# A change to a kernel

A Trainium2 kernel in raw Bass. Each change is traced through the code before it is run; then its result is given, and at the end why.

## The inputs

From the reference program:

~~~python
D_MODEL = 1024
BATCH = 1
SEQ = 256
DEPTH = 1
DEC_BATCH = 8
DEC_SEQ = 4
PAST_LEN = 1024
PAGE_SIZE = 128
CONV_CH = D_MODEL // 2
CONV_K = 3
N_HEADS = 8
N_KV_HEADS = 2
GROUP = N_HEADS // N_KV_HEADS
HEAD_DIM = 64
CMP_STRIDE = 16
CMP_LEN = 2 * CMP_STRIDE
CMP_HIDDEN = 2 * HEAD_DIM
SEL_BLOCK = 64
SEL_TOPN = 16
WINDOW = 512
BAND_BLOCK = 128
Q_BLOCK = 128
ROPE_THETA = 10000.0
PEER_HEADS = 8
PEER_NKEYS = 128
PEER_EXPERTS = PEER_NKEYS * PEER_NKEYS
PEER_QDIM = 256
PEER_HALF = PEER_QDIM // 2
PEER_TOPK = 16
PEER_BLOCK = 128
RMS_EPS = 1e-6
NEG = -1e30
FORCE_BONUS = 1e4
Q_W = N_HEADS * HEAD_DIM
KV_W = N_KV_HEADS * HEAD_DIM
IN_SIZES = (CONV_CH, CONV_CH, CONV_CH, Q_W, KV_W, KV_W, KV_W, KV_W, KV_W, KV_W, 3 * N_HEADS, 2 * D_MODEL)
IN_WIDTH = sum(IN_SIZES)
kernel_name = 'hybrid_shortconv_nsa_peer_step'
~~~

The reference program's inputs, by name, type and shape:

~~~text
x_prompt: float32 [1, 256, 1024]
x_sample: float32 [8, 4, 1024]
cache_cmp_k: float32 [1, 80, 128, 2, 64]
cache_cmp_v: float32 [1, 80, 128, 2, 64]
cache_slc_k: float32 [1, 80, 128, 2, 64]
cache_slc_v: float32 [1, 80, 128, 2, 64]
cache_win_k: float32 [1, 8, 512, 2, 64]
cache_win_v: float32 [1, 8, 512, 2, 64]
state_conv: float32 [1, 8, 2, 512]
page_table: int32 [8, 8]
norm_mix: float32 [1, 1024]
w_in: float32 [1, 1024, 4888]
conv_w: float32 [1, 3, 512]
cmp_pos_k: float32 [1, 32, 64]
cmp_w1_k: float32 [1, 32, 64, 128]
cmp_b1_k: float32 [1, 128]
cmp_w2_k: float32 [1, 128, 64]
cmp_pos_v: float32 [1, 32, 64]
cmp_w1_v: float32 [1, 32, 64, 128]
cmp_b1_v: float32 [1, 128]
cmp_w2_v: float32 [1, 128, 64]
q_norm: float32 [1, 64]
k_norm_cmp: float32 [1, 64]
k_norm_slc: float32 [1, 64]
k_norm_win: float32 [1, 64]
w_out_conv: float32 [1, 512, 1024]
w_out_nsa: float32 [1, 512, 1024]
w_o: float32 [1, 1024, 1024]
norm_ffn: float32 [1, 1024]
peer_wq: float32 [1, 1024, 2048]
peer_sub_keys: float32 [1, 8, 2, 128, 128]
peer_u: float32 [1, 16384, 1024]
peer_v: float32 [1, 16384, 1024]
~~~

## The kernel

This version passes the check below. Parts that the changes do not touch are left out, as marked.

~~~python
from contextlib import ExitStack
import numpy as np
import concourse.bass as bass
from concourse import mybir
D = 1024
SEQ = 256
NB = 8
NQ = 4
PAST = 1024
PAGE = 128
NPOOL = 80
NH, NG, R = 8, 2, 4
# ... lines 13 to 17 left out
PH, PK, PTOP = 8, 128, 16
EPS = 1e-6
NEG = -1e30
P = 128
NS = NB * NQ
NT = SEQ + NS
KC = D // P
TILES = [(0, P), (P, P), (2 * P, NS)]
QKV = 12 * HD + 4 * NG * HD + 3 * NH
PIECES = [(0, 512), (512, 512), (1024, QKV - 1024)]
PAGES = PAST // PAGE
SETB = 4
# ... lines 30 to 37 stand in the diff
I32 = mybir.dt.int32
U32 = mybir.dt.uint32
# ... lines 40 to 43 left out
W_TOK, W_CONV, W_MG, W_YC, W_YN, W_O, W_Q, W_U, W_V, W_END = 0, 12, 24, 40, 44, 48, 56, 72, 200, 328
def columns(parts):
    at, out = 0, {}
# ... lines 47 to 56 left out
AR, USED = columns([("a", 10752), ("b", 6984), ("qnT", 1024), ("qrT", 1024), ("qbn", 256), ("qbr", 256), ("ksT", NT),
                    ("kwT", NT), ("z", 4 * NT), ("oT", 4 * NT), ("up", 4 * 258), ("us", 4 * NB * 6), ("vnew", 768),
                    ("kcT", 4 * P + 16), ("vc", 9 * P), ("sec", 256), ("hid", 256), ("kcn", 5 * P),
                    ("vset", 6144), ("kring", 1536), ("xcp", 512), ("rr", 2 * NT)])
# ... lines 61 to 76 stand in the diff
            return ctx.enter_context(nc.sbuf_tensor(name, shape, dt))
        def sem(name):
            return ctx.enter_context(nc.semaphore(name))
        ps = ctx.enter_context(nc.psum_tensor("ps", [P, 8, 512], F32))
        aux = sb("aux", [P, AUX])
# ... lines 82 to 92 stand in the diff
        rg = aux[:, STATS + 96 + 9 * NH:STATS + 102 + 9 * NH]
        bias = aux[:, STATS + 102 + 9 * NH:STATS + 104 + 9 * NH]
        def C(name, n=P):
            a, b = CONST[name]
            return cst[0:n, a:b]
        def M(name):
            a, b = SMALL[name]
            return sml[:, a:b]
        def ar(name, lo=0, n=None):
            a, b = AR[name]
            return arena[:, a + lo:(b if n is None else a + lo + n)]
        def rt(name):
            a, b = RT[name]
            return arena[:, UP0 + a:UP0 + b]
        def over(x, axis, n):
            y = x.unsqueeze(axis)
            shape = list(y.shape)
            shape[axis] = n
            return y.broadcast_to(shape)
# ... lines 112 to 118 stand in the diff
        tmpq = ar("b", 3 * QKV + 1536, 768)
        xsq = ar("b", 0, KC * NT).rearrange("p (k n) -> p k n", k=KC)
        xsq2 = ar("vset", 0, KC * NT).rearrange("p (k n) -> p k n", k=KC)
# ... lines 122 to 131 left out
        qbn = ar("qbn").rearrange("p (b m) -> p b m", b=NB)
        qbr = ar("qbr").rearrange("p (b m) -> p b m", b=NB)
# ... lines 134 to 136 left out
        up = ar("up").rearrange("p (k n) -> p k n", k=4)
# ... lines 138 to 141 left out
        sec, hid = ar("sec"), ar("hid")
# ... lines 143 to 147 left out
        S = Sems()
        ring_in = [sem(f"ring_in{i}") for i in range(RING)]
        def link_on(eng, s):
            count = [0]
            def link(ins):
                count[0] += 1
                ins.then_inc(s, 1)
                eng.wait_ge(s, count[0])
# ... lines 156 to 158 left out
        def load_chunks(eng, i):
# ... lines 160 to 162 left out
            for j in range(16):
                page = eng.value_load(ptab[0:1, 16 * t + j:16 * t + j + 1], min_val=0, max_val=NPOOL - 1)
                eng.dma_start(xc[:, i % 3, j, :, :, :].rearrange("p k g c -> p (k g c)"),
                              A["cache_cmp_" + "kv"[v]][bass.ds(page, 1)].rearrange("o p c -> (o p) c")).then_inc(S[f"xc_in{i % 6}"], 16)
        def load_keys(eng, b, h):
# ... lines 168 to 174 left out
            if h == 2:
                eng.dma_start(kplaces[b % 4][2], A["cache_win_kT"][b]).then_inc(S[f"k_in{b % 4}_2"], 16)
                return
            for p in range(4):
                at = b * PAGES + 4 * h + p
# ... lines 180 to 191 stand in the diff
        @block.sync
        def _(sp):
# ... lines 194 to 202 stand in the diff
                    sp.dma_start(ring[:, i % RING, 0:2 * w], A[f"wtok{i // 4}"][i % 4]).then_inc(ring_in[i % RING], 16)
                    return
                src = A["wT"][i - W_CONV] if i < W_YC else A["wout"][i - W_YC]
                sp.dma_start(ring[:, i % RING, :], src).then_inc(ring_in[i % RING], 16)
            for i in range(W_CONV):
                load(i)
                if i == RING - 1:
                    sp.dma_start(ar("a", 0, 4096), A["w1"]).then_inc(S["w1_in"], 16)
                    sp.wait_ge(S["ptab_in"], 16)
# ... lines 212 to 215 left out
            for i in range(W_CONV, W_U):
# ... lines 217 to 228 left out
                if i == W_YN - 1:
                    sp.dma_start(xT[:, :, :], A["xT"]).then_inc(S["x_again"], 16)
                    for b in range(4, NB):
                        load_keys(sp, b, 1)
# ... lines 233 to 258 stand in the diff
                for b4 in range(SETB):
                    b = SETB * s + b4
                    for p in range(PAGES):
                        page = pool.value_load(ptab[0:1, b * PAGES + p:b * PAGES + p + 1], min_val=0, max_val=NPOOL - 1)
                        pool.dma_start(vset[s][:, (b4 * 8 + p) * P:(b4 * 8 + p + 1) * P],
                                       A["cache_slc_v"][bass.ds(page, 1)].rearrange("o p c -> (o p) c")).then_inc(S[f"v_in{s}"], 16)
                    pool.dma_start(vset[s][:, 4096 + b4 * 512:4096 + (b4 + 1) * 512].rearrange("p (t c) -> p t c", t=4),
                                   A["cache_win_v"][b].rearrange("(t p) c -> p t c", p=P)).then_inc(S[f"v_in{s}"], 16)
# ... lines 267 to 274 left out
            pool.wait_ge(S["comp_mm"], 10)
            load_values(1)
# ... lines 277 to 292 stand in the diff
            act.dma_start(sml[:, :], A["smalls"]).then_inc(S["smalls_in"], 16)
            for i in range(4):
                act.wait_ge(S[f"x_in{i}"], 16)
                act.activation(xsq[:, 2 * i:2 * i + 2, :], xT[:, 2 * i:2 * i + 2, :], ACT.Square).then_inc(S["x_squared"], 1)
            act.wait_ge(S["x_var"], 1)
            act.activation(rr[:, 1, :], rr[:, 0, :], ACT.Sqrt).then_inc(S["x_std"], 1)
            act.wait_ge(S["ptab_in"], 16)
            load_chunks(act, 2)
            for p, (c0, w) in enumerate(PIECES):
                act.wait_ge(S["slots_used"], 4 * (p + 1))
                for t, (n0, n) in enumerate(TILES):
                    act.activation(ptok[0:n, t, c0:c0 + w], ps[0:n, 3 * (p % 2) + t, 0:w], ACT.Copy).then_inc(S["tok_copied"], 1)
# ... lines 305 to 309 left out
            for t, (n0, n) in enumerate(TILES):
# ... lines 311 to 319 left out
                for v, src in enumerate([qr[0:n, 640:768], ptok[0:n, t, C_VS + P:C_VS + 2 * P]]):
                    done = S[["k_rows_out", "rows_out"][v]]
                    if t < 2:
                        act.dma_start(O[["kw", "vw"][v]][n0:n0 + n, :], src).then_inc(done, 16)
# ... lines 324 to 326 left out
                if t < 2:
                    act.activation(qnT[:, :, n0:n0 + n], ps[:, 0, :].rearrange("p (r n) -> p r n", r=R), ACT.Copy)
                    act.activation(qrT[:, :, n0:n0 + n], ps[:, 1, :].rearrange("p (r n) -> p r n", r=R), ACT.Copy)
                    for v in range(2):
                        for g in range(NG):
                            for s2 in range(2):
                                act.activation(xcp[64 * s2:64 * s2 + 64, v, :, g, 8 * t:8 * t + 8],
# ... lines 334 to 340 stand in the diff
                                act.activation(
                                    q[64 * g:64 * g + 64, :, 16 * g:16 * g + 16].rearrange("p b (q r) -> p b q r", r=R)[:, :, :, r],
                                    ps[64 * g:64 * g + 64, i, r * P:r * P + NS].rearrange("p (b q) -> p b q", b=NB), ACT.Copy)
                act.activation(ksT[:, n0:n0 + n], ps[:, 2, 0:n], ACT.Copy)
                act.activation(kwT[:, n0:n0 + n], ps[:, 2, P:P + n], ACT.Copy).then_inc(S["qT_copied"], 1)
            copy_cc(3)
            for t, (n0, n) in enumerate(TILES):
                act.activation(sg[0:n, t, :], ptok[0:n, t, C_NG:C_NG + 24], ACT.Exp, scale=-1.0).then_inc(S["gate_exp"], 1)
            act.wait_ge(S["u_ready"], 4)
            cstate = O["cstate"].rearrange("p (k n) -> p k n", k=4)
            act.dma_start(cstate[:, :, 0:2], up[:, :, 256:258]).then_inc(S["conv_out"], 16)
# ... lines 352 to 412 left out
            def copy_weights(s):
                act.wait_ge(S["sp_turned"], s + 1)
                act.activation(pT[:, 0:1024], ps[:, 0:2, :].rearrange("p b c -> p (b c)"), ACT.Copy).then_inc(S["spT_act"], 1)
# ... lines 416 to 424 left out
            copy_weights(0)
            sample_exps(1)
# ... lines 427 to 495 stand in the diff
            def mean_square(rr):
                dve.tensor_scalar(rr[:, 0, :], ps[:, 0, 0:NT], 1.0 / D, EPS, ALU.mult, ALU.add).then_inc(S["x_var"], 1)
            def scaled(out, k, gain, rr):
# ... lines 499 to 503 left out
            mean_square(rr)
            dve.wait_ge(S["x_std"], 1)
# ... lines 506 to 512 stand in the diff
                dve.wait_ge(S["tok_copied"], 3 + t + 1)
# ... lines 514 to 519 left out
                dve.tensor_scalar(st[0:n, 0:12], st[0:n, 0:12], 1.0 / HD, EPS, ALU.mult, ALU.add).then_inc(S["qk_var"], 1)
# ... lines 521 to 525 left out
                q3, t3 = heads(qn[0:n, :]), heads(tmpq[0:n, :])
# ... lines 527 to 683 left out
            for m in range(KC):
                y_product(W_YN, m)
                if m:
                    dve.wait_ge(S["merged"], m)
# ... lines 688 to 721 stand in the diff
                        for i in range(groups):
# ... lines 723 to 740 left out
                t3 = tv.rearrange("p (h k) -> p h k", h=PH)
                link(dve.tensor_copy(z8[:, 0:8], t3[:, :, 0]))
                dve.tensor_tensor(t3, t3, over(z8[:, 0:8], 2, PTOP), ALU.subtract).then_inc(S["top_shift"], 1)
# ... lines 744 to 749 left out
                for c in range(2):
                    place = abf[:, c * P:(c + 1) * P].rearrange("p (h k) -> p h k", h=PH)
                    link(dve.tensor_tensor(eq.rearrange("p (k a) -> p k a", a=PTOP), over(abf[:, c * P:(c + 1) * P], 2, PTOP),
# ... lines 753 to 758 stand in the diff
                dve.tensor_tensor(gi[:, 0:P].rearrange("p (h k) -> p h k", h=PH), t3, over(z8[:, 8:16], 2, PTOP), ALU.mult).then_inc(S["routed"], 1)
            dve.wait_ge(S["route_turned"], 1)
            last = dve.tensor_copy(aux[:, LISTS:HOT].rearrange("p (i n) -> p i n", i=3), ps[:, 5:8, 0:NT])
# ... lines 762 to 846 stand in the diff
                slot_ready(pe, i)
                for k in range(n):
                    last = pe.matmul(ps[:, bank, 0:NT], ring[:, i % RING, at + k * P:at + (k + 1) * P], rhs[:, k, :],
                                     start=(k == 0), stop=(k == n - 1))
                return last
# ... lines 852 to 958 left out
            for u in range(4):
                qt, g = u // 2, u % 2
                nk = P * (qt + 1)
                lane, n0 = slice(64 * g, 64 * g + 64), qt * P
# ... lines 963 to 1002 left out
            def score(s):
# ... lines 1004 to 1006 left out
                for b4 in range(SETB):
                    b = SETB * s + b4
                    rows = slice(32 * b4, 32 * b4 + 32)
# ... lines 1010 to 1074 left out
            pe.wait_ge(S["yc_used"], KC)
            for m in range(KC):
# ... lines 1077 to 1079 left out
                last.then_inc(S["slots_used" if m % 2 else "y_even"], 1)
            pe.wait_ge(S["merged"], KC)
            for m in range(KC):
                if m >= 2:
                    pe.wait_ge(S["x1_ready"], m - 1)
                project(W_O + m, 2 + m % 2, mg).then_inc(S["slots_used"], 1)
# ... lines 1086 to 1114 stand in the diff
                if t == 2:
                    pe.wait_ge(S["pk_copied"], 1)
                for i in range(16):
# ... lines 1118 to 1178 stand in the diff
    def put(name, x):
        a, b = CONST[name]
# ... lines 1181 to 1186 left out
    for t, (n0, n) in enumerate(TILES):
# ... lines 1188 to 1190 left out
    put("iota", np.tile(np.arange(P, dtype=f), (P, 1)))
# ... lines 1192 to 1220 left out
def kernel(x_prompt, x_sample, cache_cmp_k, cache_cmp_v, cache_slc_k, cache_slc_v, cache_win_k, cache_win_v, state_conv,
# ... lines 1222 to 1229 left out
    cut = np.cumsum([0, 512, 512, 512, 512, P, P, P, P, P, P, 24, 2048])
    cb, cc, ch, q, kc, vc, ks, vs, kw, vw, ng, mg = (w[:, cut[i]:cut[i + 1]] for i in range(12))
    q = q.reshape(D, NG, R, HD).transpose(0, 2, 1, 3).reshape(D, 512)
    tok = np.concatenate([q, ks, kw, kc, vc, vs, vw, ng], 1)
# ... lines 1234 to 1268 left out
    arrays, A, O = {}, {}, {}
    for name, v in feed.items():
        v = np.ascontiguousarray(v)
        arrays["in_" + name] = v
        A[name] = nc.dram_tensor("in_" + name, v.shape, mybir.dt.from_np(v.dtype), kind="ExternalInput").ap()
    shapes = {"yT": (P, KC, NT), "kc": (NT, P), "vc": (NT, P), "ks": (NT, P), "vs": (NT, P), "kw": (SEQ, P), "vw": (SEQ, P),
              "wk": (NB, WINDOW, P), "wv": (NB, WINDOW, P), "cstate": (P, 4 * 18)}
    for name, shape in shapes.items():
        O[name] = nc.dram_tensor("out_" + name, shape, F32, kind="ExternalOutput").ap()
# ... lines 1278 to 1289 left out
~~~

## The check

Each version is built for the chip and then run in the instruction-level simulator with its race detector on. The run must end, and the outputs must be finite and agree with the reference within bounds. A version can fail by a data race, a semaphore race, a deadlock, NaN or inf, wrong values, a read of memory that it has not written, or a refusal by the build. The simulator fills memory that was never written with NaN and refuses most reads of bytes that still belong to an earlier tile. The race detector takes semaphore waits and drains, with what follows from them, as order. Queue order serves between TensorE's matmuls and transposes, except in the row-tile case below; on another engine it does not order a compute instruction's write after an earlier compute instruction's read, whatever the distance. It also counts as data races, when nothing orders them, two engines on one PSUM bank and 32-partition quadrant, reads included; two matmuls from different row tiles of one tiling mode into one bank and quadrant; and two Pool instructions in which different Q7 cores both read or both write the same 16 partitions, the cores being counted from each operand's start partition. A wait on an engine's compute instruction covers its earlier compute instructions. Most reads of SBUF or PSUM bytes last written under another tensor's name are refused, padding included.

## Change 1, to the kernel above

~~~diff
--- before.py
+++ after.py
@@ -30,8 +30,10 @@
 SCALE = HD ** -0.5
 RING = 4
 HALF = PK // 2
-GT = 9
-VBANK = (4, 5, 6, 7)
+GRP = 4
+GROUPS = NT // GRP
+EXP_AT, TURN_AT, ROUTE_AT = 46, 49, 51
+VBANK = ((4, 5, 6, 7), (0, 1, 2, 3))
 F32 = mybir.dt.float32
 F32R = mybir.dt.float32r
 BF16 = mybir.dt.bfloat16
@@ -61,16 +63,21 @@
 assert USED <= ARENA, (USED, ARENA)
 UP0 = HALF * NT
 RT, USED = columns([("qq", 16 * NT), ("sub", 2048), ("sp", 3 * 2048), ("lv", 256), ("li", 256), ("lf", 256),
-                    ("tv", 128), ("ti", 128), ("ab", 256), ("abf", 256), ("gi", 9 * P), ("z8", 16), ("rr", 2 * NT)])
+                    ("tv", 3 * 128), ("ti", 128), ("ab", 256), ("abf", 256), ("gi", 9 * P), ("z8", 48), ("rr", 2 * NT)])
 RT["cand"], RT["eq"] = (0, 2048), (2048, 4096)
 assert USED <= HALF * NT, USED
 STATS = NCONST + NSMALL
 LISTS, HOT = P, P + 3 * NT
-AUX = max(STATS + 96 + 9 * NH + 8, HOT + GT * (P + HALF))
+AUX = max(STATS + 96 + 9 * NH + 8, HOT + 2 * GRP * 2 * P)
 UNITS = [(t, v) for v in range(2) for t in range(5)]
 PAGED = [u for u, (t, v) in enumerate(UNITS) if t < 4]
-def staged(i):
-    return 2 * (i - W_Q)
+def w_group(j):
+    return j - ROUTE_AT
+def weighed_before(j):
+    return min(max(w_group(j) + 1, 0), GROUPS) * GRP
+def v_tile(t):
+    pp, dh = t // 2, t % 2
+    return pp // 32 * 64 + dh * 32 + pp % 32
 def program(nc, A, O):
     with ExitStack() as ctx:
         def sb(name, shape, dt=F32):
@@ -82,11 +89,16 @@
         cst, sml = aux[:, 0:NCONST], aux[:, NCONST:STATS]
         ring = sb("ring", [P, RING, 1024])
         xT = sb("xT", [P, KC, NT])
-        mov_hi, mov_lo = sb("mov_hi", [P, KC, NT], F32R), sb("mov_lo", [P, KC, NT], F32R)
-        w_hi, w_lo = sb("w_hi", [P, 2, 512], F32R), sb("w_lo", [P, 2, 512], F32R)
+        with nc.sbuf_tensor("v_even", [P, 3200], F32):
+            with nc.sbuf_tensor("h2", [P, KC, NT], F32) as h2, nc.sbuf_tensor("gap", [P, 320], F32), \
+                    nc.sbuf_tensor("act_low", [P, 2, NT], F32) as act_low:
+                pass
+        w_hi, w_lo, mov_hi, mov_lo = [None] * 2, [None] * 2, [None] * 2, [None] * 2
+        for i in range(2):
+            w_hi[i], w_lo[i] = sb(f"w_hi{i}", [P, 1024], F32R), sb(f"w_lo{i}", [P, 1024], F32R)
+            mov_hi[i], mov_lo[i] = sb(f"mov_hi{i}", [P, 2 * NT], F32R), sb(f"mov_lo{i}", [P, 2 * NT], F32R)
         ptab = sb("ptab", [1, 64], I32)
-        oh = aux[:, HOT:HOT + GT * (P + HALF)].rearrange("p (x c) -> p x c", x=GT)
-        zero16 = sb("zero16", [P, NT], BF16)
+        oh = aux[:, HOT:HOT + 2 * GRP * 2 * P].rearrange("p (i x c) -> p i x c", i=2, x=GRP)
         arena = sb("arena", [P, ARENA])
         st = aux[:, STATS:STATS + 96]
         sg = aux[:, STATS + 96:STATS + 96 + 9 * NH].rearrange("p (t c) -> p t c", t=3)
@@ -112,7 +124,8 @@
         ident = C("ident")
         rr = ar("rr").rearrange("p (i n) -> p i n", i=2)
         rr2 = rt("rr").rearrange("p (i n) -> p i n", i=2)
-        h2 = arena[:, 0:KC * NT].rearrange("p (k n) -> p k n", k=KC)
+        hg = arena[:, 0:KC * NT].rearrange("p (k n) -> p k n", k=KC)
+        rows = arena[:, :].rearrange("p (j n) -> p j n", n=NT)
         ptok = ar("b", 0, 3 * QKV).rearrange("p (t c) -> p t c", t=3)
         qn = ar("b", 3 * QKV, 768)
         qr = ar("b", 3 * QKV + 768, 768)
@@ -180,12 +193,6 @@
                 page = eng.value_load(ptab[0:1, at:at + 1], min_val=0, max_val=NPOOL - 1)
                 eng.dma_start(kplaces[b % 4][h][:, p * P:(p + 1) * P], A["cache_slc_k"][bass.ds(page, 1)].rearrange("o p c -> (o p) c"))\
                     .then_inc(S[f"k_in{b % 4}_{h}"], 16)
-        hot_first = mov_hi[:, 4:8, :].rearrange("p k n -> p (k n)").rearrange("p (x c) -> p x c", x=GT)
-        hot_second = mov_lo[:, 4:8, :].rearrange("p k n -> p (k n)").rearrange("p (x c) -> p x c", x=GT)
-        hot_eq = aux[:, HOT:HOT + GT * HALF].rearrange("p (x c) -> p x c", x=GT)
-        hot_sum = aux[:, HOT + GT * HALF:HOT + 2 * GT * HALF].rearrange("p (x c) -> p x c", x=GT)
-        route_parts = ps[:, 1:4, :].rearrange("p b c -> p (b c)")[:, 0:GT * P].rearrange("p (n j) -> p n j", n=GT)
-        gT_low = aux[:, HOT + 2 * GT * HALF:HOT + 2 * GT * HALF + NT]
         block = ctx.enter_context(nc.Block())
         def slot_ready(eng, i):
             eng.wait_ge(ring_in[i % RING], 16 * (i // RING + 1))
@@ -194,9 +201,7 @@
             for i in range(4):
                 sp.dma_start(xT[:, 2 * i:2 * i + 2, :], A["xT"][:, 2 * i:2 * i + 2, :]).then_inc(S[f"x_in{i}"], 16)
             def load(i):
-                if i >= W_Q + RING:
-                    sp.wait_ge(S["lo_ready"], 2 + staged(i - RING + 1))
-                elif i >= RING:
+                if i >= RING:
                     sp.wait_ge(S["slots_used"], i - RING + 1)
                 if i < W_CONV:
                     w = PIECES[i // 4][1]
@@ -233,26 +238,25 @@
                         load_keys(sp, b, 2)
                 if i == W_Q - 1:
                     sp.dma_start(rt("sub"), A["sub"]).then_inc(S["sub_in"], 16)
-            with sp.Fori(0, PK // RING) as it:
-                for s in range(RING):
-                    sp.wait_ge(S["lo_ready"], it * (2 * RING) + (2 + staged(W_U - RING + s + 1)))
-                    sp.dma_start(ring[:, s, :], A["uT"][bass.ds(it * RING + s, 1)].rearrange("o p c -> (o p) c")).then_inc(ring_in[s], 16)
-            with sp.Fori(0, PK // RING) as it:
-                for s in range(RING):
-                    sp.wait_ge(S["lo_ready"], it * (2 * RING) + (2 + staged(W_V - RING + s + 1)))
-                    sp.dma_start(ring[:, s, :], A["v"][bass.ds(it * RING + s, 1)].rearrange("o p c -> (o p) c")).then_inc(ring_in[s], 16)
+            for j in range(PK):
+                sp.wait_ge(S["slots_used"], W_U + j - RING + 1)
+                sp.dma_start(ring[:, j % RING, :], A["uT"][j]).then_inc(ring_in[j % RING], 16)
+            for t in range(PK):
+                if t < RING:
+                    sp.wait_ge(S["slots_used"], W_V + t - RING + 1)
+                else:
+                    sp.wait_ge(S["w_low"], t - RING + 1)
+                sp.dma_start(ring[:, t % RING, :], A["v"][v_tile(t)]).then_inc(ring_in[t % RING], 16)
             for q in range(2):
-                sp.wait_ge(S["y_ready"], 3 + q)
+                sp.wait_ge(S["y_ready"], 4 * (q + 1))
                 sp.dma_start(O["yT"][:, 4 * q:4 * q + 4, :], xT[:, 4 * q:4 * q + 4, :]).then_inc(S["y_out"], 16)
             sp.wait_ge(S["y_out"], 32)
         @block.gpsimd
         def _(pool):
-            pool.memset(ar("qbn"), 0.0).then_inc(S["u_free"], 2)
-            pool.memset(ar("qbr"), 0.0).then_inc(S["hi_used"], 2)
-            pool.memset(up[:, :, 0:2], 0.0).then_inc(S["w_free"], 1)
-            pool.memset(hid[:, 0:128], 0.0).then_inc(S["lo_used"], 2)
-            pool.memset(hid[:, 128:256], 0.0).then_inc(S["lo_ready"], 2)
-            pool.memset(zero16[:, :], 0.0).then_inc(S["zeroed"], 1)
+            pool.memset(ar("qbn"), 0.0).then_inc(S["zeroed"], 1)
+            pool.memset(ar("qbr"), 0.0).then_inc(S["zeroed"], 1)
+            pool.memset(up[:, :, 0:2], 0.0).then_inc(S["zeroed"], 1)
+            pool.memset(hid[:, :], 0.0).then_inc(S["zeroed"], 1)
             pool.dma_start(ptab[:, :], A["pages"]).then_inc(S["ptab_in"], 16)
             pool.wait_ge(S["ptab_in"], 16)
             def load_values(s):
@@ -277,16 +281,6 @@
             for b in (2, 1, 3, 4, 5, 6, 7):
                 load_keys(pool, b, 0)
             pool.wait_ge(S["win_kept"], 32)
-            def split_low(s, n, it=None, step=0):
-                at = lambda c: c if it is None else it * step + c
-                for h in range(2):
-                    pool.wait_ge(S["hi_ready"], at(n + h + 1))
-                    pool.wait_ge(S["lo_used"], at(n + h + 1))
-                    pool.tensor_tensor(w_lo[:, h, :], ring[:, s, h * 512:(h + 1) * 512], w_hi[:, h, :].bitcast(F32), ALU.subtract)\
-                        .then_inc(S["lo_ready"], 1)
-            with pool.Fori(0, (W_END - W_Q) // RING) as it:
-                for s in range(RING):
-                    split_low(s, 2 * s, it, 2 * RING)
         @block.scalar
         def _(act):
             act.dma_start(cst[:, :], A["consts"]).then_inc(S["consts_in"], 16)
@@ -334,7 +328,7 @@
                                                ps[64 * g:64 * g + 64, 2, 256 + v * P:256 + (v + 1) * P]
                                                .rearrange("p (c k s) -> p s k c", k=8, s=2)[:, s2, :, :], ACT.Copy)
                 else:
-                    act.wait_ge(S["zeroed"], 1)
+                    act.wait_ge(S["zeroed"], 4)
                     for i, q in enumerate((qbn, qbr)):
                         for g in range(NG):
                             for r in range(R):
@@ -427,69 +421,61 @@
             copy_heads(0)
             copy_weights(1)
             copy_heads(1)
-            def high_tokens(k, again=0):
-                act.wait_ge(S["h2_in"], 4 * again + k // 2 + 1)
-                act.activation(mov_hi[:, k:k + 2, :], h2[:, k:k + 2, :], ACT.Copy).then_inc(S["h2_high"], 1)
             for k in range(KC):
                 act.wait_ge(S["x1_ready"], k + 1)
                 act.activation(xsq2[:, k, :], xT[:, k, :], ACT.Square).then_inc(S["x_squared"], 1)
-                if k % 2:
-                    high_tokens(k - 1)
             act.wait_ge(S["x_var"], 2)
             act.activation(rr2[:, 1, :], rr2[:, 0, :], ACT.Sqrt).then_inc(S["x_std"], 1)
-            def split_high(i, it=None):
-                n = staged(i)
-                at = lambda c, step: c if it is None else it * step + c
-                act.wait_ge(ring_in[i % RING], at(16 * (i // RING + 1), 16))
-                for h in range(2):
-                    act.wait_ge(S["hi_used"], at(n + h + 1, 2 * RING))
-                    act.wait_ge(S["lo_ready"], at(n + h + 1, 2 * RING))
-                    act.activation(w_hi[:, h, :], ring[:, i % RING, h * 512:(h + 1) * 512], ACT.Copy).then_inc(S["hi_ready"], 1)
-            for i in range(W_Q, W_U):
-                split_high(i)
-            act.wait_ge(S["lo_used"], 2 + staged(W_U))
-            for k in range(0, KC, 2):
-                high_tokens(k, 1)
-            split_high(W_U)
             for t, (n0, n) in enumerate(TILES):
                 act.wait_ge(S["pk_mm"], t + 1)
                 b0 = 4 * ((t + 1) % 2)
                 act.activation(rt("sp")[0:n, t * 2048:(t + 1) * 2048], ps[0:n, b0:b0 + 4, :].rearrange("p b c -> p (b c)"), ACT.Copy)\
                     .then_inc(S["pk_copied"], 1)
-            def gelus(it, j0, ahead=RING):
-                for s in range(RING):
-                    if s < ahead:
-                        split_high(W_U + j0 + s + 1, it)
-                    act.wait_ge(S["lo_used"], it * (2 * RING) + (2 + staged(W_U + j0 + s + 1)))
-                    act.activation(arena[:, bass.ds((it * RING + (j0 + s)) * NT, NT)], ps[:, s % 2, 0:NT], ACT.Gelu).then_inc(S["u_free"], 1)
-            for t, (n0, n) in enumerate(TILES):
-                with act.Fori(0, 4) as it:
-                    gelus(it, 16 * t)
-                act.wait_ge(S["top_shift"], t + 1)
-                act.activation(rt("tv")[0:n, :], rt("tv")[0:n, :], ACT.Exp).then_inc(S["top_exp"], 1)
-            with act.Fori(0, 4) as it:
-                gelus(it, 48)
-            act.wait_ge(S["route_copied"], 1)
-            with act.Fori(0, HALF // RING - 1) as it:
-                gelus(it, HALF)
-            with act.Fori(0, 1) as it:
-                gelus(it, PK - RING, RING - 1)
-            act.wait_ge(S["w_free"], 1 + 32)
-            for q in range(4):
-                if q == 2:
-                    act.wait_ge(S["w_free"], 1 + 64)
-                with act.Fori(0, 8) as it:
-                    for s in range(RING):
-                        act.wait_ge(S["lo_used"], it * (2 * RING) + (2 + staged(W_V + 32 * q + s - 1)))
-                        act.activation(mov_hi[:, 2 * (s % 2):2 * (s % 2) + 2, :].rearrange("p j n -> p (j n)"),
-                                       arena[:, bass.ds((it * 8 + (HALF * (q // 2) + 2 * s)) * NT, 2 * NT)], ACT.Copy)\
-                            .then_inc(S["mov_high"], 1)
-                        split_high(W_V + 32 * q + s, it)
-                        if q < 2 and s % 2:
-                            n = 32 + 16 * q + s // 2 + 1
-                            act.wait_ge(S["route_mm"], it * 2 + n)
-                            act.wait_ge(S["w_free"], it * 2 + n)
-                            act.activation(hot_sum, route_parts[:, :, HALF:P], ACT.Copy).then_inc(S["low_copied"], 1)
+            def gelu_tile(j):
+                act.wait_ge(S["slots_used"], W_U + j + 1)
+                cut = weighed_before(j)
+                if cut:
+                    if j >= ROUTE_AT + 2:
+                        act.wait_ge(S["tile_weighed"], j - ROUTE_AT - 1)
+                    last = act.activation(act_low[:, j % 2, 0:cut], ps[:, j % 2, 0:cut], ACT.Gelu)
+                if cut < NT:
+                    last = act.activation(rows[:, j, cut:NT], ps[:, j % 2, cut:NT], ACT.Gelu)
+                last.then_inc(S["u_done"], 1)
+            def store_weights(g):
+                j, bank = ROUTE_AT + g, 2 + g % 6
+                act.wait_ge(S["route_mm"], g + 1)
+                act.activation(rows[:, j:PK, GRP * g:GRP * g + GRP], ps[:, bank, :].rearrange("p (x c) -> p c x", x=GRP)[:, j:PK, :], ACT.Copy)\
+                    .then_inc(S["stored"], 1)
+            def mov_high(pp):
+                if pp >= 2:
+                    act.wait_ge(S["lo_used"], 2 * (pp - 2) + 2)
+                    act.wait_ge(S["mov_low"], pp - 1)
+                act.activation(mov_hi[pp % 2][:, :], arena[:, 2 * pp * NT:(2 * pp + 2) * NT], ACT.Copy).then_inc(S["mov_high"], 1)
+            def w_high(t):
+                act.wait_ge(ring_in[t % RING], 16 * ((W_V + t) // RING + 1))
+                if t >= 2:
+                    act.wait_ge(S["hi_used"], t - 1)
+                    act.wait_ge(S["w_low"], t - 1)
+                act.activation(w_hi[t % 2][:, :], ring[:, t % RING, :], ACT.Copy).then_inc(S["w_high"], 1)
+            for j in range(PK):
+                if j == EXP_AT:
+                    act.wait_ge(S["top_shift"], 3)
+                    for t, (n0, n) in enumerate(TILES):
+                        act.activation(rt("tv")[0:n, t * P:(t + 1) * P], rt("tv")[0:n, t * P:(t + 1) * P], ACT.Exp).then_inc(S["top_exp"], 1)
+                if 0 <= w_group(j) < GROUPS:
+                    store_weights(w_group(j))
+                if j == PK - 1:
+                    act.wait_ge(S["direct"], GROUPS)
+                    act.wait_ge(S["tile_weighed"], 2)
+                    mov_high(0)
+                    w_high(0)
+                gelu_tile(j)
+            for t in range(1, PK):
+                if t % 2 == 0:
+                    if t == 2:
+                        act.wait_ge(S["tile_weighed"], PK - ROUTE_AT)
+                    mov_high(t // 2)
+                w_high(t)
         @block.vector
         def _(dve):
             link = link_on(dve, S["dve_order"])
@@ -506,7 +492,7 @@
             link(dve.reciprocal(rr[:, 0, :], rr[:, 1, :]))
             for k in range(KC):
                 scaled(xT, k, M("norm_mix"), rr).then_inc(S["h_ready"], 1)
-            dve.wait_ge(S["zeroed"], 1)
+            dve.wait_ge(S["zeroed"], 4)
             dve.tensor_copy(us[:, :, :, 0:2], M("state").rearrange("p (k b n) -> p k b n", k=4, b=NB))
             heads = lambda x: x.rearrange("p (h d) -> p h d", d=HD)
             def head_rows(t, n):
@@ -688,34 +674,27 @@
                 link(dve.tensor_tensor(mt, ps[:, 4 + m % 2, 0:NT], mg[:, 8 + m, :], ALU.mult))
                 dve.tensor_tensor(mg[:, m, :], mg[:, m, :], mt, ALU.add).then_inc(S["merged"], 1)
             dve.wait_ge(S["x_again"], 16)
-            def low_tokens(k, again=0):
-                dve.wait_ge(S["h2_high"], 4 * again + k // 2 + 1)
-                dve.tensor_tensor(mov_lo[:, k:k + 2, :], h2[:, k:k + 2, :], mov_hi[:, k:k + 2, :].bitcast(F32), ALU.subtract)\
-                    .then_inc(S["h2_split"], 1)
             for m in range(KC):
                 dve.wait_ge(S["slots_used"], W_O + m + 1)
                 dve.tensor_tensor(xT[:, m, :], xT[:, m, :], ps[:, 2 + m % 2, 0:NT], ALU.add).then_inc(S["x1_ready"], 1)
                 dve.wait_ge(S["x1_ready"], m + 1)
-                last = dve.tensor_scalar(h2[:, m, :], xT[:, m, :], M("norm_ffn")[:, m:m + 1], None, ALU.mult)
-                if m % 2:
-                    last.then_inc(S["h2_in"], 1)
-                    low_tokens(m - 1)
+                dve.tensor_scalar(hg[:, m, :], xT[:, m, :], M("norm_ffn")[:, m:m + 1], None, ALU.mult).then_inc(S["hg_ready"], 1)
             dve.wait_ge(S["x_sumsq"], 2)
             mean_square(rr2)
             dve.wait_ge(S["x_std"], 2)
             link(dve.reciprocal(rr2[:, 0, :], rr2[:, 1, :]))
             for i in range(16):
-                dve.wait_ge(S["lo_used"], 2 + staged(W_Q + i + 1))
-                dve.tensor_tensor(rt("qq")[:, i * NT:(i + 1) * NT], ps[:, i % 2, 0:NT], rr2[:, 0, :], ALU.mult).then_inc(S["qq_copied"], 1)
-                if i in (3, 5, 7, 9):
-                    two = h2[:, i - 3:i - 1, :]
-                    dve.tensor_tensor(two, two, over(rr2[:, 0, :], 1, 2), ALU.mult).then_inc(S["h2_in"], 1)
-            for k in range(0, KC, 2):
-                low_tokens(k, 1)
+                dve.wait_ge(S["slots_used"], W_Q + i + 1)
+                dve.tensor_tensor(rt("qq")[:, i * NT:(i + 1) * NT], ps[:, 6 + i % 2, 0:NT], rr2[:, 0, :], ALU.mult).then_inc(S["qq_copied"], 1)
+                if i < KC:
+                    if i == 0:
+                        dve.wait_ge(S["hg_ready"], KC)
+                    dve.tensor_tensor(h2[:, i, :], hg[:, i, :], rr2[:, 0, :], ALU.mult).then_inc(S["h2_ready"], 1)
             for t, (n0, n) in enumerate(TILES):
                 sp, cand, eq = (rt(x)[0:n, :] for x in ("sp", "cand", "eq"))
                 sp = sp[:, t * 2048:(t + 1) * 2048]
                 lv, li, lf, tv, ti, ab, abf, z8 = (rt(x)[0:n, :] for x in ("lv", "li", "lf", "tv", "ti", "ab", "abf", "z8"))
+                tv, z8 = tv[:, t * P:(t + 1) * P], z8[:, 16 * t:16 * t + 16]
                 gi = rt("gi")[0:n, 3 * P * t:3 * P * (t + 1)]
                 def top16(groups, width, src, val, idx):
                     for half in range(2):
@@ -753,6 +732,10 @@
                                            over(C("iota16", n), 1, P), ALU.is_equal))
                     link(dve.tensor_tensor(e4, e4, over(lf4[:, :, c, :], 2, PTOP), ALU.mult))
                     link(dve.tensor_reduce(gi[:, (1 + c) * P:(2 + c) * P], eq.rearrange("p (k a) -> p k a", a=PTOP), AX.X, ALU.add))
+            for t, (n0, n) in enumerate(TILES):
+                tv, z8 = rt("tv")[0:n, t * P:(t + 1) * P], rt("z8")[0:n, 16 * t:16 * t + 16]
+                t3 = tv.rearrange("p (h k) -> p h k", h=PH)
+                gi = rt("gi")[0:n, 3 * P * t:3 * P * (t + 1)]
                 dve.wait_ge(S["top_exp"], t + 1)
                 link(dve.tensor_reduce(z8[:, 0:8], t3, AX.X, ALU.add))
                 link(dve.reciprocal(z8[:, 8:16], z8[:, 0:8]))
@@ -762,85 +745,56 @@
             last.then_inc(S["route_copied"], 1)
             dve.wait_ge(S["route_copied"], 1)
             gT, i1T, i2T = (aux[:, LISTS + i * NT:LISTS + (i + 1) * NT] for i in range(3))
-            def one_hots(it, g):
-                for x in range(GT):
-                    n = it * (2 * GT) + (g * GT + x)
-                    dve.tensor_scalar(oh[:, x, 0:P], C("iota"), i1T[:, bass.ds(n, 1)], None, ALU.is_equal)
-                    last = dve.tensor_scalar(oh[:, x, P:P + HALF], C("iota")[:, 0:HALF],
-                                             i2T[:, bass.ds(n, 1)], gT[:, bass.ds(n, 1)], ALU.is_equal, ALU.mult)
+            def one_hots(g):
+                if g >= 2:
+                    dve.wait_ge(S["route_mm"], g - 1)
+                for x in range(GRP):
+                    n = g * GRP + x
+                    dve.tensor_scalar(oh[:, g % 2, x, 0:P], C("iota"), i1T[:, n:n + 1], None, ALU.is_equal)
+                    last = dve.tensor_scalar(oh[:, g % 2, x, P:2 * P], C("iota"), i2T[:, n:n + 1], gT[:, n:n + 1], ALU.is_equal, ALU.mult)
                 last.then_inc(S["oh_ready"], 1)
-            def weigh(it, g):
-                dve.wait_ge(S["route_mm"], it * 2 + (g + 1))
-                w = arena[:, 0:HALF * NT].rearrange("p (j n) -> p n j", n=NT)[:, bass.ds(it * (2 * GT) + g * GT, GT), :]
-                dve.tensor_tensor(w, ps[:, 2:4, :].rearrange("p b c -> p (b c)")[:, 0:GT * HALF].rearrange("p (n j) -> p n j", n=GT),
-                                  w, ALU.mult).then_inc(S["w_free"], 1)
-            def first_rows(tok):
-                dve.tensor_tensor(hot_first, over(C("iota"), 1, GT), over(i1T[:, bass.ds(tok, GT)], 2, P), ALU.is_equal)
-            def second_places(tok):
-                dve.tensor_tensor(hot_eq, over(C("iota")[:, HALF:P], 1, GT), over(i2T[:, bass.ds(tok, GT)], 2, HALF), ALU.is_equal)\
-                    .then_inc(S["eq_ready"], 1)
-            def second_rows(it, g0):
-                tok = it * (2 * GT) + g0 * GT
-                dve.wait_ge(S["eq_ready"], it * 2 + (g0 + 1))
-                dve.tensor_tensor(hot_second[:, :, 0:HALF], hot_eq, over(gT[:, bass.ds(tok, GT)], 2, HALF), ALU.mult)
-                dve.tensor_tensor(hot_second[:, :, HALF:P], hot_eq, over(gT_low[:, bass.ds(tok, GT)], 2, HALF), ALU.mult)\
-                    .then_inc(S["oh_ready"], 1)
-            def weigh_split(it, g0):
-                dve.wait_ge(S["low_copied"], it * 2 + (g0 + 1))
-                dve.tensor_tensor(hot_sum, route_parts[:, :, 0:HALF], hot_sum, ALU.add).then_inc(S["sum_ready"], 1)
-                dve.wait_ge(S["sum_ready"], it * 2 + (g0 + 1))
-                w = arena[:, HALF * NT:PK * NT].rearrange("p (j n) -> p n j", n=NT)[:, bass.ds(it * (2 * GT) + g0 * GT, GT), :]
-                dve.tensor_tensor(w, hot_sum, w, ALU.mult).then_inc(S["w_free"], 1)
-            def split_moving(it, q, s):
-                dve.wait_ge(S["mov_high"], it * RING + (32 * q + s + 1))
-                two = slice(2 * (s % 2), 2 * (s % 2) + 2)
-                dve.tensor_tensor(mov_lo[:, two, :].rearrange("p j n -> p (j n)"),
-                                  arena[:, bass.ds((it * 8 + (HALF * (q // 2) + 2 * s)) * NT, 2 * NT)],
-                                  mov_hi[:, two, :].rearrange("p j n -> p (j n)").bitcast(F32), ALU.subtract)\
-                    .then_inc(S["mov_ready"], 1)
-            dve.wait_ge(S["u_free"], 2 + HALF)
-            with dve.Fori(0, 16) as it:
-                for g in range(2):
-                    one_hots(it, g)
-                    weigh(it, g)
-            dve.wait_ge(S["u_free"], 2 + PK)
-            link(dve.tensor_copy(hot_first.rearrange("p x c -> p (x c)")[:, 0:NT], gT))
-            link(dve.tensor_tensor(gT_low, gT, hot_first.rearrange("p x c -> p (x c)")[:, 0:NT].bitcast(F32), ALU.subtract))
-            first_rows(0)
-            second_places(0)
-            for q in range(4):
-                if q == 0:
-                    dve.wait_ge(S["w_free"], 1 + 32)
-                if q == 2:
-                    dve.wait_ge(S["w_free"], 1 + 64)
-                if q >= 2:
-                    with dve.Fori(0, 8) as it:
-                        for s in range(RING):
-                            split_moving(it, q, s)
-                else:
-                    split_moving(0, q, 0)
-                    for times, at in ((7, 0), (1, 7)):
-                        with dve.Fori(0, times) as it:
-                            for s in range(0, RING, 2):
-                                g0 = 16 * q + 2 * at + s // 2
-                                tok = it * (2 * GT) + (g0 + 1) * GT
-                                more = g0 < 31
-                                second_rows(it, g0)
-                                split_moving(it, q, RING * at + s + 1)
-                                if more:
-                                    dve.wait_ge(S["oh_ready"], it * 2 + (32 + g0 + 1))
-                                    second_places(tok)
-                                dve.wait_ge(S["route_mm"], it * 2 + (32 + g0 + 1))
-                                if more:
-                                    first_rows(tok)
-                                if RING * at + s + 2 < 32:
-                                    split_moving(it, q, RING * at + s + 2)
-                                weigh_split(it, g0)
-                dve.wait_ge(S["lo_used"], 2 + staged(W_V + 32 * (q + 1)))
+            def weigh_rows(g):
+                j, bank = ROUTE_AT + g, 2 + g % 6
+                dve.wait_ge(S["u_done"], j)
+                dve.wait_ge(S["route_mm"], g + 1)
+                w = rows[:, 0:j, GRP * g:GRP * g + GRP]
+                dve.tensor_tensor(w, ps[:, bank, :].rearrange("p (x c) -> p c x", x=GRP)[:, 0:j, :], w, ALU.mult).then_inc(S["direct"], 1)
+            def weigh_tile(j):
+                dve.wait_ge(S["u_done"], j + 1)
+                cut = weighed_before(j)
+                dve.tensor_tensor(rows[:, j, 0:cut], act_low[:, j % 2, 0:cut], rows[:, j, 0:cut], ALU.mult).then_inc(S["tile_weighed"], 1)
+            def w_low_part(t):
+                dve.wait_ge(S["w_high"], t + 1)
+                if t >= 2:
+                    dve.wait_ge(S["lo_used"], t - 1)
+                dve.tensor_tensor(w_lo[t % 2][:, :], ring[:, t % RING, :], w_hi[t % 2][:, :].bitcast(F32), ALU.subtract).then_inc(S["w_low"], 1)
+            def mov_low_part(pp):
+                dve.wait_ge(S["mov_high"], pp + 1)
+                if pp >= 2:
+                    dve.wait_ge(S["hi_used"], 2 * (pp - 2) + 2)
+                dve.tensor_tensor(mov_lo[pp % 2][:, :], arena[:, 2 * pp * NT:(2 * pp + 2) * NT], mov_hi[pp % 2][:, :].bitcast(F32), ALU.subtract)\
+                    .then_inc(S["mov_low"], 1)
+            one_hots(0)
+            for j in range(ROUTE_AT, PK):
+                g = w_group(j)
+                if g + 1 < GROUPS:
+                    one_hots(g + 1)
+                if g < GROUPS:
+                    weigh_rows(g)
+                if g:
+                    weigh_tile(j - 1)
+            mov_low_part(0)
+            w_low_part(0)
+            weigh_tile(PK - 1)
+            for t in range(1, PK):
+                if t % 2 == 0:
+                    mov_low_part(t // 2)
+                w_low_part(t)
+            for dh in range(2):
+                dve.wait_ge(S["lo_used"], PK - 1 + dh)
                 for m in range(4):
-                    x = xT[:, 4 * (q % 2) + m, :]
-                    last = dve.tensor_tensor(x, x, ps[:, VBANK[m], 0:NT], ALU.add)
-                last.then_inc(S["y_ready"], 1)
+                    x = xT[:, 4 * dh + m, :]
+                    dve.tensor_tensor(x, x, ps[:, VBANK[dh][m], 0:NT], ALU.add).then_inc(S["y_ready"], 1)
         @block.tensor
         def _(pe):
             def project(i, bank, rhs, n=KC, at=0):
@@ -1086,29 +1040,17 @@
                 if m >= 2:
                     pe.wait_ge(S["x_squared"], 4 + m - 1)
                     square_sum(xsq2, m - 2)
+            for k in range(KC):
+                pe.wait_ge(S["hg_ready"], k + 1)
+            project(W_Q, 6, hg).then_inc(S["slots_used"], 1)
             for k in range(KC - 2, KC):
                 pe.wait_ge(S["x_squared"], 4 + k + 1)
                 last = square_sum(xsq2, k)
             last.then_inc(S["x_sumsq"], 1)
-            def split_project(n, bank, it=None):
-                at = lambda c: c if it is None else it * (2 * RING) + c
-                for h in range(2):
-                    pe.wait_ge(S["hi_ready"], at(n + h + 1))
-                    for mov in (mov_hi, mov_lo):
-                        for k in range(4):
-                            last = pe.matmul(ps[:, bank, 0:NT], w_hi[:, h, k * P:(k + 1) * P], mov[:, 4 * h + k, :],
-                                             start=(h == 0 and k == 0 and mov is mov_hi), stop=False, skip_group_check=True)
-                    last.then_inc(S["hi_used"], 1)
-                    pe.wait_ge(S["lo_ready"], at(2 + n + h + 1))
-                    for k in range(4):
-                        last = pe.matmul(ps[:, bank, 0:NT], w_lo[:, h, k * P:(k + 1) * P], mov_hi[:, 4 * h + k, :],
-                                         start=False, stop=(h == 1 and k == 3), skip_group_check=True)
-                    last.then_inc(S["lo_used"], 1)
-            pe.wait_ge(S["h2_split"], 4)
-            for i in range(16):
+            for i in range(1, 16):
                 if i >= 2:
                     pe.wait_ge(S["qq_copied"], i - 1)
-                split_project(staged(W_Q + i), i % 2)
+                project(W_Q + i, 6 + i % 2, hg).then_inc(S["slots_used"], 1)
             pe.wait_ge(S["qq_copied"], 16)
             pe.wait_ge(S["sub_in"], 16)
             for t, (n0, n) in enumerate(TILES):
@@ -1118,61 +1060,54 @@
                     last = pe.matmul(ps[0:n, 4 * ((t + 1) % 2) + i // 4, (i % 4) * P:(i % 4 + 1) * P], rt("qq")[:, i * NT + n0:i * NT + n0 + n],
                                      rt("sub")[:, i * P:(i + 1) * P], start=True, stop=True)
                 last.then_inc(S["pk_mm"], 1)
-            def expert_tile(it, j0, s):
-                pe.wait_ge(S["u_free"], it * RING + (j0 + s + 1))
-                split_project(staged(W_U + j0 + s), s % 2, it)
-            def routing_split(it, g):
-                pe.wait_ge(S["oh_ready"], it * 2 + (32 + g + 1))
-                pe.wait_ge(S["w_free"], it * 2 + (32 + g + 1))
-                for x in range(GT):
-                    last = pe.matmul(ps[:, 1 + x // 4, x % 4 * P:(x % 4 + 1) * P], hot_first[:, x, :], hot_second[:, x, :], start=True, stop=True)
-                last.then_inc(S["route_mm"], 1)
-            def routing(it, g):
-                pe.wait_ge(S["oh_ready"], it * 2 + (g + 1))
-                pe.wait_ge(S["w_free"], it * 2 + (g + 1))
-                for x in range(GT):
-                    at = x * HALF
-                    last = pe.matmul(ps[:, 2 + at // 512, at % 512:at % 512 + HALF], oh[:, x, 0:P], oh[:, x, P:P + HALF], start=True, stop=True)
+            def turn_routes():
+                pe.wait_ge(S["routed"], 3)
+                for t, (n0, n) in enumerate(TILES):
+                    for i in range(3):
+                        last = pe.transpose(ps[:, 5 + i, n0:n0 + n], rt("gi")[0:n, (3 * t + i) * P:(3 * t + i + 1) * P], ident[0:n, 0:n])
+                last.then_inc(S["route_turned"], 1)
+            def route(g):
+                pe.wait_ge(S["oh_ready"], g + 1)
+                if g >= 6:
+                    pe.wait_ge(S["direct"], g - 5)
+                    pe.wait_ge(S["stored"], g - 5)
+                for x in range(GRP):
+                    last = pe.matmul(ps[:, 2 + g % 6, x * P:(x + 1) * P], oh[:, g % 2, x, 0:P], oh[:, g % 2, x, P:2 * P], start=True, stop=True)
                 last.then_inc(S["route_mm"], 1)
             pe.wait_ge(S["pk_copied"], 2)
-            pe.wait_ge(S["h2_split"], 8)
-            with pe.Fori(0, HALF // RING) as it:
-                for s in range(RING):
-                    expert_tile(it, 0, s)
-            pe.wait_ge(S["routed"], 3)
-            for t, (n0, n) in enumerate(TILES):
-                for i in range(3):
-                    last = pe.transpose(ps[:, 5 + i, n0:n0 + n], rt("gi")[0:n, (3 * t + i) * P:(3 * t + i + 1) * P], ident[0:n, 0:n])
-            last.then_inc(S["route_turned"], 1)
-            with pe.Fori(0, HALF // RING) as it:
-                for s in range(RING):
-                    expert_tile(it, HALF, s)
-                    if s % 2 == 0:
-                        routing(it, s // 2)
-            pe.wait_ge(S["u_free"], 2 + PK)
-            for q in range(4):
-                if q:
-                    pe.wait_ge(S["y_ready"], q)
-                for m in range(4):
-                    pe.matmul(ps[:, VBANK[m], 0:NT], zero16[:, 0:P], zero16[:, :], start=True, stop=False, skip_group_check=True)
-                with pe.Fori(0, 8) as it:
-                    for s in range(RING):
-                        n = staged(W_V + 32 * q + s)
-                        pe.wait_ge(S["mov_ready"], it * RING + (32 * q + s + 1))
-                        for h in range(2):
-                            pe.wait_ge(S["hi_ready"], it * (2 * RING) + (n + h + 1))
-                            for m in range(4):
-                                for mov in (mov_hi, mov_lo):
-                                    last = pe.matmul(ps[:, VBANK[m], 0:NT], w_hi[:, h, m * P:(m + 1) * P], mov[:, 2 * (s % 2) + h, :],
-                                                     start=False, stop=False, skip_group_check=True)
-                            last.then_inc(S["hi_used"], 1)
-                            pe.wait_ge(S["lo_ready"], it * (2 * RING) + (2 + n + h + 1))
-                            for m in range(4):
-                                last = pe.matmul(ps[:, VBANK[m], 0:NT], w_lo[:, h, m * P:(m + 1) * P], mov_hi[:, 2 * (s % 2) + h, :],
-                                                 start=False, stop=False, skip_group_check=True)
-                            last.then_inc(S["lo_used"], 1)
-                        if q < 2 and s % 2 == 0:
-                            routing_split(it, 16 * q + s // 2)
+            pe.wait_ge(S["h2_ready"], KC)
+            for j in range(PK):
+                if j == TURN_AT:
+                    turn_routes()
+                if 0 <= w_group(j) < GROUPS:
+                    route(w_group(j))
+                if j >= 2:
+                    pe.wait_ge(S["u_done"], j - 1)
+                project(W_U + j, j % 2, h2).then_inc(S["slots_used"], 1)
+            def value_tile(t):
+                pp, dh = t // 2, t % 2
+                pe.wait_ge(S["w_high"], t + 1)
+                pe.wait_ge(S["mov_low"], pp + 1)
+                for h in range(2):
+                    for m in range(4):
+                        for mov in (mov_hi, mov_lo):
+                            last = pe.matmul(ps[:, VBANK[dh][m], 0:NT], w_hi[t % 2][:, h * 512 + m * P:h * 512 + (m + 1) * P],
+                                             mov[pp % 2][:, h * NT:(h + 1) * NT],
+                                             start=(pp == 0 and h == 0 and mov is mov_hi), stop=False, skip_group_check=True)
+                last.then_inc(S["hi_used"], 1)
+                pe.wait_ge(S["w_low"], t + 1)
+                for h in range(2):
+                    for m in range(4):
+                        last = pe.matmul(ps[:, VBANK[dh][m], 0:NT], w_lo[t % 2][:, h * 512 + m * P:h * 512 + (m + 1) * P],
+                                         mov_hi[pp % 2][:, h * NT:(h + 1) * NT],
+                                         start=False, stop=(pp == HALF - 1 and h == 1), skip_group_check=True)
+                last.then_inc(S["lo_used"], 1)
+            pe.wait_ge(S["direct"], GROUPS)
+            pe.wait_ge(S["stored"], GROUPS)
+            for t in range(PK):
+                if t == 1:
+                    pe.wait_ge(S["u_done"], PK)
+                value_tile(t)
 def constants():
     f = np.float32
     c = np.zeros((P, NCONST), f)
~~~

### Trace

1. Hunks in order.
- Constants: `GRP=4`, `GROUPS=72`, `EXP_AT, TURN_AT, ROUTE_AT = 46, 49, 51`, two `VBANK` sets.
- `RT`: `tv` and `z8` tripled; `AUX` uses `HOT+2048`; new `w_group`, `weighed_before`, `v_tile`.
- Allocation: scoped `v_even`, `h2`, `gap`, `act_low`; paired `w_hi/w_lo/mov_hi/mov_lo`; new `oh`; `zero16` removed.
- Views `hg`, `rows` on `arena`; `hot_*` views removed.
- SP: ring reloads wait on `slots_used` or `w_low`; `y_ready` 4, 8.
- Pool: four memsets on `zeroed`; `split_low` removed.
- ACT: `zeroed` 4; `gelu_tile`, `store_weights` (banks 2..7), `mov_high`, `w_high`.
- DVE: `zeroed` 4; `hg`, `h2`, `qq` from banks 6/7; `one_hots`, `weigh_rows` (banks 2..7), `weigh_tile`, low parts, final adds.
- PE: `project` for W_Q and W_U, `turn_routes`, `route`, `value_tile`.

2. Space. `NT=288`. `RT` total: 4608+2048+6144+768+384+128+512+1152+48+576 = 16368 ≤ 64·288 = 18432. Removed: 2·2304+2·1024 floats plus `zero16` (144) = 6800. Added: 2·3200 = 6400, plus at most 3040−2720 = 320 in `aux`. SBUF use shrinks. `ARENA` is left out, so the divisibility needed by `rows` is not decided here.

3. Aliases. If freed space is reused in order, set 0 (1024+1024+576+576 = 3200) lies on `v_even`. Set 1 lies on `h2` (0..2304), `gap`, `act_low` (2624..3200): `w_hi1`, `w_lo1` and part of `mov_hi1` over `h2`, `mov_lo1` over `act_low`. Is `h2` overwritten while PE reads it? `w_high(1)` follows `gelu_tile(127)`, which waited `slots_used >= W_U+128`, the last `project(..., h2)`. `w_low_part(1)` waits `w_high >= 2`, so it follows too. `mov_high(1)` follows `act.wait_ge(S["tile_weighed"], 77)`. DVE counts tiles 51..126 in the loop (76) and tile 127 after it: 77. `mov_low_part(1)` waits `mov_high >= 2`, so `act_low` has been read out before it is overwritten. Each name is written before its first read.

4. `zeroed`: four increments from Pool, and both waits ask for the full 4. The counters that lost their priming (`hi_used`, `lo_used`) now have waits guarded by `t >= 2` or `pp >= 2`.

5. Ring. `slots_used` now gains 16 from W_Q (1 + 15), reaching 72 = `W_U`, then 200 = `W_V`. 72 and 200 are multiples of 4, so `j % RING` matches `slot_ready`. Load `j=0` waits 69 (item 68, slot 0). V load `t=4` waits `w_low >= 1`, whose instruction waited `w_high >= 1`; both readers of slot 0 are done. `v_tile`: `t=1` gives 32, `t=64` gives 64, `t=127` gives 127, equal to the old index `32q+s` with `dh=q%2` and `pp=32(q//2)+s`.

6. `hg` occupies `rows` 0..7. `gelu_tile(0)` overwrites row 0 after `slots_used >= 73`. That matmul follows the W_Q projections on PE and `pe.wait_ge(S["h2_ready"], KC)`, which covers the DVE reads of `hg`. The earlier users of banks 6 and 7, before `project(W_Q, 6, hg)`, are left out.

7. Progress. ACT at `j=46` waits `top_shift >= 3`, which DVE reaches from `pk_copied` alone. PE at `j=49` waits `routed >= 3`; the exps need only `gelu_tile(45)` before them, and PE has issued tile 45. At `j=127` ACT waits `direct >= 72`; `weigh_rows(71)` needs `u_done >= 122`, already given. `w_high(0)` needs V tile 0, loaded after `slots_used >= 197` (expert 124). No cycle appears.

8. Columns of `rows`. At `j=51`, `cut=4`: `store_weights(0)` writes rows 51..127, columns 0:4; `gelu_tile(51)` writes `act_low[0:4]` and `rows[51, 4:288]`; `weigh_rows(0)` scales rows 0..50, columns 0:4, after `u_done >= 51`. At `j=90`, `g=39`, `cut=160`: the store covers columns 156:160 and the Gelu starts at 160. At `j=122`, `cut=288`, the Gelu writes only `act_low`. Reuse of `act_low` at `j=53` waits `tile_weighed >= 1`, which is tile 51, the same slot. Rows 64 and up overlay `rt`; `route_mm >= 1` follows `oh_ready`, `route_copied` and `route_turned`, so `gi` has been consumed. The SBUF side is disjoint or ordered.

9. `oh` and bank reuse. `one_hots(2)` waits `route_mm >= 1` before rewriting slot 0. `route(6)` rewrites bank 2 after `direct >= 1` and `stored >= 1`. `route(3)` writes bank 5 after `oh_ready >= 4`, later than the copy out of banks 5..7. The PE writes are guarded against both readers.

10. The two readers of one routing bank. With `bank = 2 + g % 6`, ACT runs `act.activation(rows[:, j:PK, ...], ps[:, bank, :]...[:, j:PK, :], ACT.Copy)` and DVE runs `dve.tensor_tensor(w, ps[:, bank, :]...[:, 0:j, :], w, ALU.mult)`, both on all 128 partitions. Does anything order them?
- ACT's order at `g=0`: `gelu_tile(50)` (brings `u_done` to 51), `store_weights(0)`, `gelu_tile(51)` (brings it to 52).
- DVE waits `u_done >= j` = 51 and `route_mm >= 1`. The value 51 comes from the instruction before the store, so it does not cover the store. The `one_hots(1)` ahead of it has no wait.
- DVE never waits on `stored`. Through PE, the wait on `stored` in `route(g)` asks only for `g-5`, short of group `g`.
- In the other direction, `store_weights(0)` waits only `route_mm >= 1`; `tile_weighed` waits begin at `j=53`, and `direct` is waited by ACT only at `j=127`.
- Middle trip `g=39`, bank 5: DVE waits `u_done >= 90` (Gelu of tile 89), again just ahead of the store. ACT's latest wait is `tile_weighed >= 37`, tile 87, issued after `weigh_rows(37)`, two groups short.
- Last trip `g=71`, bank 7: `u_done >= 122`, and the store sits between Gelu 121 and Gelu 122.
The Trainium skill, "PSUM — Partial Sum Buffer", states that a ScalarE read and a VectorE read on one bank and quadrant collide, even on disjoint columns. The check counts two engines on one bank and quadrant as a data race, reads included. Both instructions are released by the same `route_mm` increment, so the pair is unordered for all 72 groups.

11. Value phase. `value_tile(0)` writes banks 4..7 after `direct >= 72` and `stored >= 72`; `value_tile(1)` writes banks 0..3 after `u_done >= 128`. Each bank gets `start=True` once, at `pp=0, h=0`. `w_high(t)` waits `hi_used` and `w_low` at `t-1`; `w_low_part(t)` waits `lo_used >= t-1`; `mov_high(2)` waits `lo_used >= 2` and `mov_low >= 1`. The final adds read banks 4..7 at `lo_used >= 127` (tile 126) while PE writes only banks 0..3. `y_ready` reaches 4 and 8 as SP expects.

12. Weighing. Counts, aliases, progress and the value phase close on printed lines. Whether the builder accepts `h2` and `act_low` after their scope ends is not settled by the printed code, and the verdict does not rest on it. The one fault traced is step 10: ACT and DVE reading one PSUM bank with no wait between them, absent on every schedule, first met at `g=0` on bank 2. The forecast is a data race of the PSUM bank-conflict kind.

Verdict before the run: it fails with a data race (chance of passing: 6 in 100).

### Result

The version failed with a data race.

~~~text
PsumBankConflict: PSUM bank conflict (core 0): Activation READ(ps) and the earlier DVE READ(ps) both use PSUM bank 2, partitions 0-31, and nothing orders them: the earlier instruction is DVE instruction #720 and engine Activation is only synchronized with DVE instructions through #711.
Prior Instruction I-7049 : DVE TensorTensor wait:S[route_mm]>=1 out=[dt.float32@arena_set:[[36864, 128], [288, 51], [1, 4]]] in=[dt.float32@ps_set+1024:[[4096, 128], [1, 51], [128, 4]], dt.float32@arena_set:[[36864, 128], [288, 51], [1, 4]]] op=AluOpType.mult  update:S[direct]++1
Current Instruction I-4835 : ACT Activation wait:S[route_mm]>=1 out=[dt.float32@arena_set+14688:[[36864, 128], [288, 77], [1, 4]]] in=[dt.float32@ps_set+1075:[[4096, 128], [1, 77], [128, 4]], 0, 1, 0] func=ActivationFunctionType.Copy  update:S[stored]++1
~~~

## Trying a fix

Step 10 found this: Activation I-4835 is `store_weights(0)`, DVE I-7049 (#720) is `weigh_rows(0)`, both released by `route_mm` on bank 2. #711 ends `one_hots(0)`. DVE needs a wait on `stored` for its own group; bank reuse is already ordered through `direct`, PE and `route_mm`.

~~~diff
--- before.py
+++ after.py
@@ -757,4 +757,5 @@
                 j, bank = ROUTE_AT + g, 2 + g % 6
                 dve.wait_ge(S["u_done"], j)
+                dve.wait_ge(S["stored"], g + 1)
                 dve.wait_ge(S["route_mm"], g + 1)
                 w = rows[:, 0:j, GRP * g:GRP * g + GRP]
~~~

`stored >= g + 1` puts each DVE read behind the ACT read of the same bank, for all 72 groups. The risk is a cycle: `store_weights(g)` needs `route(g)`, whose one-hots precede `weigh_rows(g)`, and the Gelus before that store need no tile weighed later than two tiles before theirs, so none closes. No space or count changes. What remains is a fault hidden behind this one, in the value phase, the reused allocations or left-out lines. Chance of passing: 85 in 100.

The patched version passed the check.

The run confirms that the added wait on `stored` removes the reported conflict and that no later fault stops the check; the patched version was not run on a chip. It cures the fault for every group. It gives up the overlap of one group's two reads, which the bank forbids. The waits on `u_done` and `route_mm` in `weigh_rows` are now implied. A wait on `direct` in `store_weights` would order the pair the other way.

## Why change 1 failed

The deciding rule is in the message and in the Trainium skill, "PSUM — Partial Sum Buffer": two engines on one bank and quadrant collide, read against read and on disjoint columns included.

Before the change, `weigh_split` waited on `low_copied`, ScalarE's own increment, before it read `route_parts`.

A chip could be harmed too: by that page, readers that overlap in time raise `PSUM_COLLISION` and mostly get wrong data (not run on a chip).

The trace in hindsight. Step 10 decided it. Step 3 rested on a guess, that freed space is reused in order, and step 6's banks 6 and 7 and the `ARENA` divisibility rested on left-out lines. So step 12 claimed too much in saying that the counts and aliases close on printed lines. The patched version differs from the failing one in one added wait, so its pass settles for the simulator that the build accepts `h2` and `act_low` after their scope ends, that `rows` divides, and that those aliases and banks raise no fault. The trace named no second fault.

To carry over. When a change splits the reading of one matmul result between ScalarE and VectorE, check that one read is ordered after the other wherever they share a PSUM bank and quadrant: by a wait on the other reader's own increment or on that of a later compute instruction or explicit drain of its engine, or by a chain of waits that leads back to it. Two waits on the producer's semaphore alone leave the readers unordered, even with disjoint columns.
